# A change to a kernel

A Trainium2 kernel in raw Bass. Each change is traced through the code before it is run; then its result is given, and at the end why.

## The inputs

From the reference program:

~~~python
D_MODEL = 1024
BATCH = 1
SEQ = 256
DEPTH = 1
HEAD_DIM = D_MODEL // 16
N_FOX_HEADS = 8
N_MOBA_HEADS = 8
FOX_WIDTH = N_FOX_HEADS * HEAD_DIM
MOBA_WIDTH = N_MOBA_HEADS * HEAD_DIM
IN_COLS = 3 * FOX_WIDTH + N_FOX_HEADS + 3 * MOBA_WIDTH + 2 * D_MODEL
Q_BLOCK = 128
MOBA_BLOCK = 256
MOBA_TOPK = 3
MOBA_Q_CHUNK = 32
PEER_HEADS = 8
PEER_N_KEYS = 128
PEER_N_EXPERTS = PEER_N_KEYS * PEER_N_KEYS
PEER_TOPK = 16
PEER_QUERY_DIM = 256
PEER_HALF = PEER_QUERY_DIM // 2
PEER_TOKEN_CHUNK = 128
EPS = 1e-6
NEG = -1e30
kernel_name = "hybrid_fox_moba_peer_adaln_block"
_drawn_inputs = setup_inputs
def setup_inputs(seed: int = 0) -> dict:
    key = jax.random.key(seed)
    ks = jax.random.split(key, 20)
    D = D_MODEL
    nrm = lambda k, shape, s: jax.random.normal(k, shape, jnp.float32) * s
    return {
        "x": nrm(ks[0], (BATCH, SEQ, D), 1.0),
        "c": nrm(ks[1], (BATCH, D), 1.0),
        "w_ada": nrm(ks[2], (DEPTH, D, 6 * D), D ** -0.5),
        "b_ada": nrm(ks[3], (DEPTH, 6 * D), 0.02),
        "norm1_g": 1.0 + nrm(ks[4], (DEPTH, D), 0.05),
        "w_in": nrm(ks[5], (DEPTH, D, IN_COLS), D ** -0.5),
        "b_fgate": jnp.linspace(1.0, 4.0, N_FOX_HEADS, dtype=jnp.float32)[None, :] + nrm(ks[6], (DEPTH, N_FOX_HEADS), 0.1),
        "fox_q_g": 1.0 + nrm(ks[7], (DEPTH, HEAD_DIM), 0.05),
        "fox_k_g": 1.0 + nrm(ks[8], (DEPTH, HEAD_DIM), 0.05),
        "moba_q_g": 1.0 + nrm(ks[9], (DEPTH, HEAD_DIM), 0.05),
        "moba_k_g": 1.0 + nrm(ks[10], (DEPTH, HEAD_DIM), 0.05),
        "w_up_fox": nrm(ks[11], (DEPTH, FOX_WIDTH, D), FOX_WIDTH ** -0.5),
        "w_up_moba": nrm(ks[12], (DEPTH, MOBA_WIDTH, D), MOBA_WIDTH ** -0.5),
        "w_out": nrm(ks[13], (DEPTH, D, D), D ** -0.5),
        "norm2_g": 1.0 + nrm(ks[14], (DEPTH, D), 0.05),
        "w_peer_q": nrm(ks[15], (DEPTH, D, PEER_HEADS * PEER_QUERY_DIM), D ** -0.5),
        "peer_sub_keys": nrm(ks[16], (DEPTH, PEER_HEADS, 2, PEER_N_KEYS, PEER_HALF), PEER_HALF ** -0.5),
        "peer_u": nrm(ks[17], (DEPTH, PEER_N_EXPERTS, D), D ** -0.5),
        "peer_v": nrm(ks[18], (DEPTH, PEER_N_EXPERTS, D), (PEER_HEADS * PEER_TOPK) ** -0.5),
    }
def setup_inputs(seed=0):
    import zlib
    import numpy as np
    out = dict(_drawn_inputs(seed))
    spreads = {}
    factors = {'b_ada': 3.555,
     'norm1_g': 3.81,
     'fox_q_g': 8.0,
     'fox_k_g': 8.0,
     'moba_q_g': 8.0,
     'moba_k_g': 8.0,
     'norm2_g': 7.963}
    for name, (base, spread) in spreads.items():
        noise = np.random.default_rng([zlib.crc32(name.encode()), seed]).standard_normal(out[name].shape)
        drawn = base * np.exp(spread * noise) if base else spread * noise
        out[name] = jnp.asarray(drawn.astype(out[name].dtype))
    for name, factor in factors.items():
        out[name] = (out[name] * factor).astype(out[name].dtype)
    return out
~~~

## The kernel

This version passes the check below. Parts that the changes do not touch are left out, as marked.

~~~python
import math
from contextlib import ExitStack
import concourse.bass as bass
from concourse import mybir
F32 = mybir.dt.float32
F32R = mybir.dt.float32r
U32 = mybir.dt.uint32
I32 = mybir.dt.int32
ALU = mybir.AluOpType
ACT = mybir.ActivationFunctionType
AX_X = mybir.AxisListType.X
P = 128
EPS = 1e-6
NEG = -1e30
HD = 64
HEADS = 8
TOPK = 16
LISTS = 2 * HEADS
WIDE = 4
NARROW = 4
NCAND = WIDE * TOPK + (TOPK - WIDE) * NARROW
NW = 4
NHI = 6
NLO = 4
ND = 8
NB = 6
NS = 3
QA, VA, KA, QB, KB, VB = range(6)
QK = (QA, KA, QB, KB)
NZ_QKV = 6
LAG = 2
HEAD_PAIRS = HEADS // 2
LOW_ROW = 32
NZ = 10
NGATE = NZ - NZ_QKV
ADA = 12
ADA_FIRST = 4
ADA_PE = ((5, 6, 7), (5, 6, 7), (5, 6, 7), (3, 6, 7))
PLAIN = 4
MOD_ROW = (0, 2, 1, 4)
ADA_DURING = {QA: 4, KA: 5}
ITEMS = [(t, g, p) for t in range(2) for g in range(2) for p in range(HEAD_PAIRS)]
ALL_STEPS = len(ITEMS) + LAG + 1
ADA_LATE = {3: 6, 6: 7, 10: 8, 14: 9}
GATE2 = (10, 11)
ADA_LATE_FIRST = min(ADA_LATE.values())
ADA_STEP = (3, 3, 3, 2, 3, 2, 2, 2, 2, 2, 2, 2, 2, 3, 2, 2, 2, 2, 7)
GATE_STEP = (2, 2, 2, 2, 2, 3, 3, 2, 2, 1, 1, 2, 1, 1, 1, 2, 2, 1, 0)
PAIRS = TOPK // 2
OUT_PARTS = (((0, 512), (512, 256), (768, 256)), ((0, 512), (512, 512)))
OUT_BLOCKS = [(n, k) for half in range(2) for n in range(2) for k in range(4 * half, 4 * half + 4)]
NO = 6
O_AHEAD = 4
EARLY = 8
ROWS = 2 * HEADS * TOPK
SPLIT = 2
ALONE = 4
Y_PARTS = [[slice(0, 512), slice(512, 1024)], [slice(0, 512), slice(512, 768), slice(768, 1024)]]
LAST_PART = (1, 2)
def y_parts_before(t):
    return sum(len(parts) for parts in Y_PARTS[:t])
GROUPS = [[(0, 1), (1, 1), (2, 2), (4, 2), (6, 2)], [(0, 2), (2, 2), (4, 2), (6, 2)]]
SLOT = {
    "h2T1": 2,
    "queries": ((None, 1, 3, 5, 13, 16, 25, 28), (7, 10, 19, 22, 31, 34, 37, 40)),
    "keys": ((None, 2, 6, 18, 30), (42, 50, 58, 70)),
    "pairs": ((None, 2, 8, 20, 32), (44, 52, 60, 72)),
    "experts": ((None, 3, 10, 22, 34), (46, 54, 62, 74)),
}
NORM2_ROOT = 1
BUFFERS = [("R2a", 0), ("R2b", 0), ("R3a", 0), ("R3b", 0), ("G", 0), ("R0a", 0), ("R0b", 0), ("R1a", 0),
           ("R1b", 0), ("W", 11), ("X", 12), ("V", 52), ("S", 53), ("E", 76), ("Ka", 88), ("Kb", 89)]
def plan_buffers():
    order, waiting = [], list(BUFFERS)
    fills, last, table = {}, {}, []
    for n in range(ROWS):
        while waiting and waiting[0][1] <= n:
            order.insert(0, waiting.pop(0)[0]) if n else order.append(waiting.pop(0)[0])
        name = order.pop(0)
        order.append(name)
        table.append((name, fills.get(name, 0), last.get(name)))
        fills[name] = fills.get(name, 0) + 1
        last[name] = n
    return table
def out_parts_before(t):
    return sum(len(parts) for parts in OUT_PARTS[:t])
def out_columns(t, q):
    first, width = OUT_PARTS[t][q]
    return slice(first, first + width)
def lay(behind, slot, stage):
    behind.setdefault(slot, []).append(stage)
def scored(t, m):
    if t == 0 and m < 2:
        return [m]
    return [m - 1, m] if m % 2 == 1 else []
def z_order(tiles):
    items = []
    behind = []
    for c in range(NZ_QKV):
        items += [("z", c, t) for t in range(tiles)]
        if c - 1 in ADA_DURING:
            items.append(("ada", ADA_DURING[c - 1]))
        if c == QA:
            items.append("f")
        if c == KB:
            items.append("Fcol")
    return items
def query_items(t, m):
    return [("qp", t, m)] + [("sc", t, m)] * (len(scored(t, m)) > 0)
def psum_plan(tiles):
# ... lines 111 to 128 left out
    for t in range(tiles):
        later += [(slot, 1, query_items(t, m)) for m, slot in enumerate(SLOT["queries"][t]) if slot is not None]
    for _, _, keys in sorted(later, key=lambda entry: entry[:2]):
        items += keys
    return {key: n for n, key in enumerate(items)}
def gate_blocks(u):
    return range(sum(GATE_STEP[:u]), sum(GATE_STEP[:u + 1]))
def block_kernel(nc, x, small, b_ada, b_fgate, norm2_g, ada_t, in_t, up_t, out_t, peer_t, keys_t, peer_uv, out):
    T, D = x.shape[1], x.shape[2]
    TILES = T // P
    KD = D // P
    HALF = D // 2
    NG = TILES * HEADS
    GW = HEADS * HD
# ... lines 143 to 146 left out
    assert TILES == 2 and KD == 8 and GW == 512 and NG * TOPK == ROWS
    chunks = [("ada", n) for n in range(ADA_FIRST)]
    chunks += [("z", QA), ("z", VA), ("ada", 4), ("z", KA), ("ada", 5), ("z", QB), ("z", KB), ("z", VB)]
    chunks += [("z", 6), ("ada", 6), ("z", 7), ("ada", 7), ("z", 8), ("ada", 8), ("ada", 9), ("z", 9), ("ada", 10), ("ada", 11)]
    chunks += [("up", 0), ("up", 1), ("out", 0), ("out", 1)]
    chunk_no = {key: n for n, key in enumerate(chunks)}
    assert [chunk_no[key] % NW for key in (("up", 0), ("up", 1), ("out", 0), ("out", 1))] == [2, 3, 0, 1]
    table = plan_buffers()
    with ExitStack() as ctx:
        def sb(name, shape, dt=F32):
            return ctx.enter_context(nc.sbuf_tensor(name, shape, dt))
        def sem(name):
            return ctx.enter_context(nc.semaphore(name))
        ring = sb("ring", [P, NW, KD, 512])
        kz = sb("kz", [P, 2, HEAD_PAIRS, 2, T])
        v_sb = sb("v_sb", [P, TILES, 2, GW])
        with ExitStack() as first:
            def sb_first(name, shape):
                return first.enter_context(nc.sbuf_tensor(name, shape, F32R))
# ... lines 166 to 188 left out
        qT = x_sb[:].rearrange("p t d -> p (t d)").rearrange("p (g a t) -> p g a t", g=2, t=T)
        tmp = sb("tmp", [P, 2, 512])
        xn_row1 = extra[:, 0:D]
        flat = score[:, 0:2, :, :].rearrange("p i a n -> p (i a n)")
        g2_row = flat[:, 0:D]
        qn = flat.rearrange("p (a n) -> p a n", n=512)
        sums_first = flat.rearrange("p (a n) -> p a n", a=2)
        cand = flat[:, 0:2 * NCAND].rearrange("p (h n) -> p h n", h=2)
        i16f = flat[:, 256:256 + 4 * TOPK].rearrange("p (l k) -> p l k", k=TOPK)
# ... lines 198 to 203 left out
        def out_hi(i):
            return hi_blocks[:, i % NO, :] if i % NO < 4 else w_hi[:, i % NO, :]
        def out_lo(i):
            return lo_blocks[:, i % NO, :] if i % NO < 4 else w_lo[:, i % NO - 4, :]
        def ada_sums(n):
            r, h = MOD_ROW[(n - ADA_FIRST) // 2], n % 2
            return rows[:, r, h * HALF:(h + 1) * HALF]
        yT = sb("yT", [P, TILES, 2, 4, P])
# ... lines 212 to 217 left out
        group_no = {(t, n): n + t * len(GROUPS[0]) for t in range(TILES) for n in range(len(GROUPS[t]))}
        silu = sb("silu", [P, KD])
        mod = sb("mod", [P, 16])
        a1 = sb("a1", [P, KD])
# ... lines 222 to 249 left out
        banks = [ctx.enter_context(nc.psum_tensor(f"bank{b}", [P, 512], F32)) for b in range(NB)]
        ps_y = ctx.enter_context(nc.psum_tensor("ps_y", [P, D], F32))
        K_flat = kz[:].rearrange("p g a j t -> p (g a j t)")
        K_rows = K_flat.rearrange("p (s d) -> p s d", d=2 * D)
        K_chunk = K_flat.rearrange("p (k n) -> p k n", n=512)
        ring_rows = ring[:].rearrange("p a k n -> p (a k n)").rearrange("p (s d) -> p s d", d=2 * D)
        places = {"V": v_sb[:].rearrange("p t g n -> p (t g n)"), "E": extra[:],
                  "G": gates[:, 1, :, :].rearrange("p a n -> p (a n)"),
# ... lines 258 to 260 left out
                  "Ka": K_rows[:, 0, :], "Kb": K_rows[:, 1, :]}
        for r in range(NW):
            places[f"R{r}a"] = ring_rows[:, 2 * r, :]
            places[f"R{r}b"] = ring_rows[:, 2 * r + 1, :]
        def uv_row(n):
            return places[table[n][0]]
        def u_row(n):
            return uv_row(n)[:, 0:D]
        def v_row(n):
            return uv_row(n)[:, D:2 * D]
        def sc_list(t, l):
            quarter = 2 if t == 0 and l >= 12 else l // 4
            return (4 * quarter + l % 4) * P
        halves = peer_uv.rearrange("r (a d) -> (r a) d", d=D)
        def blocks_of(place):
            return place.rearrange("p (k n) -> p k n", n=512)
        peer_runs = [[K_chunk], [blocks_of(places["V"]), blocks_of(spare[:])],
                     [blocks_of(extra[:]), blocks_of(yT[:, 0].rearrange("p g b n -> p (g b n)")),
                      blocks_of(fx[:].rearrange("p a n -> p (a n)")),
                      blocks_of(score[:, 2].rearrange("p j n -> p (j n)"))],
                     [blocks_of(sc[:, 12 * P:16 * P]), blocks_of(yT[:, 1].rearrange("p g b n -> p (g b n)")),
                      K_chunk[:, 0:5, :]]]
        peer_from = [[sum(run.shape[1] for run in runs[:r]) for r in range(len(runs) + 1)] for runs in peer_runs]
        def peer_block(m, k):
            return next(run[:, k - first, :] for run, first in zip(peer_runs[m], peer_from[m]) if k < first + run.shape[1])
        s_small = sem("small_loaded")
        s_bf = sem("forget_bias_loaded")
        s_x = sem("x_loaded")
        s_chunk = [sem(f"chunk_landed{n}") for n in range(NW)]
        s_peer = [sem(f"query_weights_landed{n}") for n in range(4)]
        s_keys = sem("sub_keys_landed")
        s_zero = sem("rows_zeroed")
        s_zero_f = sem("forget_rows_zeroed")
        s_zero_k = sem("other_heads_rows_of_keys_zeroed")
        s_bias = sem("ada_bias_rows_loaded")
        s_acc = sem("ada_partials_ready")
        s_ada_half = sem("first_half_of_chunk_landed")
        s_summed = sem("ada_partials_summed")
        s_mod_rows = sem("first_modulation_rows_copied")
        s_mod_cols = sem("first_modulation_columns_ready")
        s_a1 = sem("norm1_factors_ready")
        s_gate = sem("gate_product_ready")
        s_gz = sem("gate_logits_ready")
        s_sigmoid = sem("gate_ready")
        s_const = sem("constants_ready")
        s_pool = sem("pool_step")
        s_dve = sem("dve_step")
        s_item = sem("psum_item_ready")
        s_bank = [sem(f"bank_read{b}") for b in range(NB)]
        s_sig = sem("sigmoid_c_ready")
        s_silu = sem("silu_ready")
        s_wf_hi = sem("forget_weights_hi_ready")
        s_wf_lo = sem("forget_weights_lo_ready")
        s_sq = sem("squares_ready")
        s_var = sem("variance_ready")
        s_root = sem("root_ready")
# ... lines 317 to 363 left out
        def bank(key):
            if key in turned_no:
                n = turned_no[key] % 2
                return ps_y[:, n * 512:(n + 1) * 512]
            return banks[plan[key] % NB]
        def await_item(eng, key):
            if key in turned_no:
                eng.wait_ge(s_turned, turned_no[key] + 1)
            else:
                eng.wait_ge(s_item, plan[key] + 1)
        def read(ins, key):
            return ins.then_inc(s_turned_read if key in turned_no else s_bank[plan[key] % NB], 1)
        def await_read(eng, key):
            if key in turned_no:
                eng.wait_ge(s_turned_read, turned_no[key] + 1)
            else:
                eng.wait_ge(s_bank[plan[key] % NB], plan[key] // NB + 1)
        def await_chunk_read(eng, n):
            what, m = chunks[n]
            if what == "ada" and m < ADA_FIRST:
                eng.wait_ge(s_summed, m + 1)
            elif what == "ada":
                eng.wait_ge(s_acc, m + 1)
            elif m == QA:
                await_item(eng, ("z", QA, TILES - 1))
            else:
                eng.wait_ge(s_w_lo, (m + 1) * KD - PLAIN)
        def await_block(eng, j):
            n, k = j // KD, j % KD
            if k < KD - 1:
                eng.wait_ge(s_w_used, n * (KD - 1) + k + 1 - PLAIN)
            elif n < NZ_QKV:
                await_item(eng, ("z", n, TILES - 1))
            else:
                eng.wait_ge(s_gate, (n - NZ_QKV + 1) * TILES)
# ... lines 399 to 411 left out
        def gates_done(u):
            return [n // KD * TILES + t for n in gate_blocks(u) if n % KD == KD - 1 for t in range(TILES)]
        block = ctx.enter_context(nc.Block())
        @block.sync
        def _(sp):
            def chunk(n):
                what, m = chunks[n]
                if n >= NW:
                    await_chunk_read(sp, n - NW)
                dst = ring[:, n % NW, :, :]
                src = {"ada": ada_t, "z": in_t, "up": up_t, "out": out_t}[what][m]
                sp.dma_start(dst, src).then_inc(s_chunk[n % NW], 16)
            def peer_run(m, r):
                first, last = peer_from[m][r:r + 2]
                sp.dma_start(peer_runs[m][r], peer_t[m, :, first:last, :]).then_inc(s_peer[m], 16)
            sp.dma_start(sm[:], small).then_inc(s_small, 16)
            sp.dma_start(x_sb[:], x[0].rearrange("(t p) d -> p t d", p=P)).then_inc(s_x, 16)
            for n in range(ADA_FIRST - 1):
                chunk(n)
            n, part = ADA_FIRST - 1, KD // 2
            sp.dma_start(ring[:, n, 0:part, :], ada_t[n, :, 0:part, :]).then_inc(s_ada_half, 16)
            sp.dma_start(ring[:, n, part:KD, :], ada_t[n, :, part:KD, :]).then_inc(s_chunk[n], 16)
            sp.wait_ge(s_zero, 2)
            for r, at in zip(MOD_ROW, (2, 3, 4, 5)):
                sp.dma_start(rows[0:1, r, :], b_ada[0:1, at * D:(at + 1) * D]).then_inc(s_bias, 16)
            for n in range(ADA_FIRST, len(chunks) - 1):
                chunk(n)
            await_item(sp, ("PT",) + ITEMS[-1])
            sp.dma_start(g2_row, norm2_g[0].partition_broadcast(P)).then_inc(s_g2, 16)
            chunk(len(chunks) - 1)
            await_item(sp, ("S", 1, 1, HEAD_PAIRS - 1))
            sp.dma_start(x_sb[:], x[0].rearrange("(t p) d -> p t d", p=P)).then_inc(s_x, 16)
            peer_run(0, 0)
            await_item(sp, ("y", 1, 1, HEAD_PAIRS - 1))
            for r in range(2):
                peer_run(1, r)
            await_item(sp, ("up", 0, 1, 1))
            for r in range(1, 4):
                peer_run(2, r)
            await_item(sp, ("o", 0, len(OUT_PARTS[0]) - 1))
            sp.dma_start(skT[:], keys_t).then_inc(s_keys, 16)
            peer_run(2, 0)
            peer_run(3, 0)
            await_item(sp, ("up", 1, 1, 1))
            peer_run(3, 1)
            await_item(sp, ("qp", 1, 1))
            peer_run(3, 2)
            for t in range(TILES):
                for n, cut in enumerate(Y_PARTS[t]):
                    if (t, n) != LAST_PART:
                        sp.wait_ge(s_yrow, y_parts_before(t) + n + 1)
                        sp.dma_start(out[0, t * P:(t + 1) * P, cut], x_sb[:, t, cut]).then_inc(s_stored, 16)
            sp.wait_ge(s_stored, 16 * y_parts_before(TILES))
        @block.gpsimd
        def _(pool):
# ... lines 467 to 475 left out
            pool.iota(dist_i, pattern=[[-1, T]], base=P, channel_multiplier=1).then_inc(s_pool, 1)
            pool.iota(iota_i[:], pattern=[[1, TOPK]], base=0, channel_multiplier=0).then_inc(s_pool, 1)
            pool.wait_ge(s_pool, 6)
            pool.memset(fx[:], 0.0).then_inc(s_zero_f, 1)
            pool.memset(F_parts[:].bitcast(F32), 0.0).then_inc(s_zero_f, 1)
            pool.wait_ge(s_zero_f, 2)
            pool.affine_select(out=mask[:], in_=mask[:], compare_op=ALU.is_ge, fill=-NEG, base=P,
                               pattern=[[-1, T]], channel_multiplier=1).then_inc(s_const, 1)
            pool.affine_select(out=sel[:], in_=sel[:], compare_op=ALU.not_equal, fill=1.0, base=0,
                               pattern=[[-1, HEADS], [0, P]], channel_multiplier=1).then_inc(s_pool, 1)
            pool.wait_ge(s_pool, 7)
            pool.affine_select(out=sel[:], in_=sel[:], compare_op=ALU.not_equal, fill=1.0, base=-LOW_ROW,
                               pattern=[[-1, HEADS], [0, P]], channel_multiplier=1).then_inc(s_const, 1)
            pool.tensor_copy(dist[:], dist_i).then_inc(s_pool, 1)
            pool.tensor_copy(iota_f[:], iota_i[:]).then_inc(s_const, 1)
            pool.wait_ge(s_pool, 8)
            pool.affine_select(out=dist[:], in_=dist[:], compare_op=ALU.is_ge, fill=-NEG, base=P,
                               pattern=[[-1, T]], channel_multiplier=1).then_inc(s_const, 1)
            for n in range(ROWS):
                name, fills, held = table[n]
                if held is None:
                    await_first_use(pool, name)
                else:
                    pool.wait_ge(s_added, held + 1)
                if n == 0:
                    pool.wait_ge(s_eid, 1)
                elif n == EARLY:
                    pool.wait_ge(s_eid, 2)
                elif n % TOPK == 0:
                    pool.wait_ge(s_eid, n // TOPK + 2)
                if n >= ROWS - SPLIT:
                    late = n - ROWS + SPLIT
                    pool.wait_ge(s_late_id, 2)
                    pool.indirect_dma_start(
                        u_row(n), None, halves,
                        bass.IndirectOffsetOnAxis(ap=late_id[:, 0, late:late + 1], axis=0)).then_inc(s_uv[name], 16)
                    continue
                pool.indirect_dma_start(
                    uv_row(n), None, peer_uv,
                    bass.IndirectOffsetOnAxis(ap=eid[:, n:n + 1], axis=0)).then_inc(s_uv[name], 16)
            for late in range(SPLIT):
                pool.indirect_dma_start(
                    v_row(ROWS - SPLIT + late), None, halves,
                    bass.IndirectOffsetOnAxis(ap=late_id[:, 1, late:late + 1], axis=0)).then_inc(s_late_v[late], 16)
        @block.vector
        def _(dve):
            steps = [0]
            def link(ins):
                steps[0] += 1
                ins.then_inc(s_dve, 1)
                dve.wait_ge(s_dve, steps[0])
            roots = [0]
            def inverse_root(n, count):
                v, r, q, m = (nrm[:, j, 0:count] for j in range(4))
                roots[0] += 1
                dve.tensor_scalar(v, ss[:, 0:count], 1.0 / n, EPS, ALU.mult, ALU.add).then_inc(s_var, 1)
                dve.wait_ge(s_root, roots[0])
                link(dve.reciprocal(r, q))
                link(dve.tensor_tensor(m, r, r, ALU.mult))
                link(dve.tensor_tensor(m, m, v, ALU.mult))
                link(dve.tensor_scalar(m, m, -0.5, 1.5, ALU.mult, ALU.add))
                link(dve.tensor_tensor(v, r, m, ALU.mult))
            def partials(first, last):
                for j in range(first, last):
                    n, k = j // KD, j % KD
                    acc = ada_sums(n)
                    no = chunk_no["ada", n]
                    w = ring[:, no % NW, k, :]
                    if k == 0:
                        dve.wait_ge(s_chunk[no % NW], 16 * (no // NW + 1))
                    ins = dve.scalar_tensor_tensor(out=acc, in0=w, scalar=silu[:, k:k + 1], in1=acc,
                                                   op0=ALU.mult, op1=ALU.add)
                    if k < KD - 1:
                        link(ins)
                    else:
                        ins.then_inc(s_acc, 1)
            def low_parts(first, last):
                for j in range(first, min(last, NZ * KD)):
                    n, k = j // KD, j % KD
                    dve.wait_ge(s_w_hi, j + 1 - PLAIN)
                    if j >= PLAIN + NLO:
                        await_block(dve, j - NLO)
                    w = ring[:, chunk_no["z", n] % NW, k, :]
                    dve.tensor_tensor(w_lo[:, j % NLO, :], w, w_hi[:, j % NHI, :].bitcast(F32),
                                      ALU.subtract).then_inc(s_w_lo, 1)
            def partials_first(n):
                acc = sums_first[:, n % 2, :]
                dve.wait_ge(s_ada_half if n == ADA_FIRST - 1 else s_chunk[n], 16)
                if n >= 2:
                    dve.wait_ge(s_summed, n - 1)
                ins = dve.tensor_scalar(acc, ring[:, n, 0, :], silu[:, 0:1], None, ALU.mult)
                for k in range(1, KD):
                    if k in ADA_PE[n]:
                        continue
                    link(ins)
                    if n == ADA_FIRST - 1 and k >= KD // 2:
                        dve.wait_ge(s_chunk[n], 16)
                    ins = dve.scalar_tensor_tensor(out=acc, in0=ring[:, n, k, :], scalar=silu[:, k:k + 1],
                                                   in1=acc, op0=ALU.mult, op1=ALU.add)
                ins.then_inc(s_acc, 1)
            middle = slice(ADA_FIRST - 1, ADA_FIRST)
            link(dve.memset(pads, 0.0))
            link(dve.memset(pads[:, KD, middle], 1.0))
            dve.wait_ge(s_small, 16)
            dve.wait_ge(s_sig, 1)
            dve.tensor_tensor(silu[:], silu[:], cols[:, 0:KD], ALU.mult).then_inc(s_silu, 1)
            dve.wait_ge(s_silu, 1)
            dve.tensor_copy(pads[:, 0:KD, middle], silu[:].unsqueeze(2)).then_inc(s_silu, 1)
            dve.wait_ge(s_wf_hi, 1)
            dve.tensor_tensor(wf_lo[:], wf, wf_hi[:].bitcast(F32), ALU.subtract).then_inc(s_wf_lo, 1)
            for n in (0, 2):
                link(dve.tensor_scalar(gain[:, n:n + 1], gain[:, n:n + 1], -HD ** -0.5, None, ALU.mult))
            dve.wait_ge(s_sq, TILES)
            inverse_root(D, TILES)
            for t in range(TILES):
                dve.tensor_scalar(xn_row1 if t else wide, x_sb[:, t, :], nrm[:, 0, t:t + 1], None,
                                  ALU.mult).then_inc(s_xn, 1)
            for n in range(ADA_FIRST):
                partials_first(n)
            dve.wait_ge(s_mod_cols, 1)
            link(dve.tensor_tensor(mod[:].rearrange("p (n m) -> p n m", m=4),
                                   ps_y[:, 512:512 + 4 * ADA_FIRST].rearrange("p (m n) -> p n m", n=ADA_FIRST),
                                   cols[:, 24:24 + 4 * ADA_FIRST].rearrange("p (n m) -> p n m", m=4), ALU.add))
            dve.scalar_tensor_tensor(out=a1[:], in0=mod[:, 8:16], scalar=1.0, in1=cols[:, 8:16],
                                     op0=ALU.add, op1=ALU.mult).then_inc(s_a1, 1)
# ... lines 601 to 609 left out
            def h_low():
                for n in range(KD // 2):
                    cut = slice(2 * n, 2 * n + 2)
                    dve.wait_ge(s_h_hi, n + 1)
                    dve.tensor_tensor(hT_lo[:, cut, :], hT[:, cut, :], hT_hi[:, cut, :].bitcast(F32),
                                      ALU.subtract).then_inc(s_h_lo, 1)
            xs, a, b = fx[0:HEADS, 0, :], fx[0:HEADS, 1, :], f_spare
            def forget_logits():
                dve.wait_ge(s_bf, 16)
                dve.wait_ge(s_zero_f, 2)
                await_item(dve, "f")
                read(dve.tensor_scalar(xs, bank("f")[0:HEADS, 0:T], bf[:, 0:1], None, ALU.add), "f")
                await_read(dve, "f")
                link(dve.scalar_tensor_tensor(out=a, in0=xs, scalar=-1.0, in1=xs, op0=ALU.mult, op1=ALU.min))
                dve.tensor_scalar(xs, xs, 0.0, None, ALU.min).then_inc(s_fneg, 1)
                dve.wait_ge(s_fneg, 1)
            def forget_plus_one():
                dve.wait_ge(s_fexp, 1)
                dve.tensor_scalar(b, b, 1.0, None, ALU.add).then_inc(s_fone, 1)
            def forget_sums():
                dve.wait_ge(s_fln, 1)
                link(dve.tensor_tensor(xs, xs, a, ALU.subtract))
                link(dve.memset(b, 1.0))
                dve.tensor_tensor_scan(a, b, xs, 0.0, ALU.mult, ALU.add).then_inc(s_F, 1)
                dve.wait_ge(s_F_hi, 1)
                dve.tensor_tensor(F_parts[LOW_ROW:LOW_ROW + HEADS, :], a, F_parts[0:HEADS, :].bitcast(F32),
                                  ALU.subtract).then_inc(s_F_lo, 1)
            z_seen = [0]
            def norm_piece(c_, piece):
                first = QK.index(c_) * TILES
                if piece < TILES:
                    t = piece
                    dve.wait_ge(s_sq, TILES + first + t + 1)
                    link(dve.tensor_reduce(ss[:, t * HEADS:(t + 1) * HEADS],
                                           tmp[:, t, :].rearrange("p (h d) -> p h d", d=HD), AX_X, ALU.add))
                elif piece == TILES:
                    inverse_root(HD, TILES * HEADS)
# ... lines 647 to 659 left out
            for c_ in range(NZ_QKV):
                if c_ == QA:
                    h_low()
                    low_parts(PLAIN, KD)
# ... lines 664 to 683 left out
            def between(u):
                for n in (gate_blocks(u - 1) if u else ()):
                    j = NZ_QKV * KD + NLO + n
                    low_parts(j, j + 1)
                first = ADA_LATE_FIRST * KD + sum(ADA_STEP[:u])
                partials(first, first + ADA_STEP[u])
# ... lines 690 to 717 left out
            def norm2_scale():
                for n in (8, 9):
                    await_read(dve, ("ada", n))
                dve.wait_ge(s_g2, 16)
                dve.scalar_tensor_tensor(out=rows[:, 1, :], in0=rows[:, 1, :], scalar=1.0, in1=g2_row,
                                         op0=ALU.add, op1=ALU.mult).then_inc(s_norm2_row, 1)
                dve.wait_ge(s_norm2_row, 1)
# ... lines 725 to 737 left out
            def low_out(first, last):
                for i in range(first, last):
                    n, k = OUT_BLOCKS[i]
                    dve.wait_ge(s_o_hi, i + 1)
                    dve.tensor_tensor(out_lo(i), ring[:, chunk_no["out", n] % NW, k, :], out_hi(i).bitcast(F32),
                                      ALU.subtract).then_inc(s_o_lo, 1)
            def low_mix(h):
                key = ("mixT", 0, h)
                some = slice(4 * h, 4 * h + 4)
                dve.wait_ge(s_mix_hi, h + 1)
                read(dve.tensor_tensor(mix_lo[:, some, :], bank(key)[:].rearrange("p (a n) -> p a n", n=P),
                                       mix_hi[:, some, :].bitcast(F32), ALU.subtract), key)
            def out_sum(t, q):
                key = ("o", t, q)
                cut = out_columns(t, q)
                width = OUT_PARTS[t][q][1]
                product = tmp[:, q % 2, 0:width]
                await_item(dve, key)
                dve.wait_ge(s_x, 32)
                read(dve.tensor_tensor(product, bank(key)[:, 0:width], rows[:, 0, cut], ALU.mult), key)
                await_read(dve, key)
                dve.tensor_tensor(x_sb[:, t, cut], x_sb[:, t, cut], product, ALU.add).then_inc(s_x1, 1)
                dve.wait_ge(s_x1, out_parts_before(t) + q + 1)
            def gained(t, q):
                cut = out_columns(t, q)
                link(dve.tensor_tensor(h2[:, t, cut], x_sb[:, t, cut], rows[:, 1, cut], ALU.mult))
# ... lines 764 to 785 left out
            def out_part(t, q):
                out_sum(t, q)
                gained(t, q)
# ... lines 789 to 829 left out
            def choose_keys(t, n):
                h, nh = GROUPS[t][n]
                await_read(dve, ("sc", t, h + nh - 1))
                top16(lambda l: v16[:, 2 * h + l, :], lambda l: i16[:, 2 * h + l, :],
                      lambda l: sc[:, sc_list(t, 2 * h + l):sc_list(t, 2 * h + l) + P], 2 * nh, found=int(t == n == 0))
# ... lines 835 to 890 left out
            def part_ids():
                dve.wait_ge(s_eid, NG + 1)
                for part in range(2):
                    dve.tensor_scalar(late_id[:, part, :], eid[:, ROWS - SPLIT:ROWS], 2.0, float(part),
                                      ALU.mult, ALU.add).then_inc(s_late_id, 1)
            lay(behind, SLOT["experts"][TILES - 1][-1], part_ids)
            first_behind = {}
            def run(slot):
                for stage in behind.get(slot, ()):
                    stage()
            def dots(pair):
                for n in (2 * pair, 2 * pair + 1):
                    dve.wait_ge(s_uv[table[n][0]], 16 * (table[n][1] + 1))
                    at = n % (2 * TOPK)
                    dve.tensor_tensor_reduce(u_row(n), u_row(n), h2[:, n // P, :], 1.0, 0.0,
                                             ALU.mult, ALU.add, adot[:, at:at + 1]).then_inc(s_dot, 1)
            def finish(t):
                product = tmp[:].rearrange("p a n -> p (a n)")
                before = y_parts_before(t)
                for n, cut in enumerate(Y_PARTS[t]):
                    if t == 0 and n == 1:
                        dve.wait_ge(s_added, P)
                    else:
                        dve.wait_ge(s_y, t + min(n, 1) + 1)
                    dve.tensor_tensor(product[:, cut], ps_y[:, cut], rows[:, 4, cut], ALU.mult).then_inc(s_ytaken, 1)
                    dve.wait_ge(s_ytaken, before + n + 1)
                    dve.tensor_tensor(x_sb[:, t, cut], x_sb[:, t, cut], product[:, cut], ALU.add).then_inc(s_yrow, 1)
                dve.wait_ge(s_yrow, y_parts_before(t + 1))
# ... lines 919 to 954 left out
        def _(act):
            rooted = [0]
            def root(count):
                rooted[0] += 1
                act.wait_ge(s_var, rooted[0])
                act.activation(nrm[:, 2, 0:count], nrm[:, 0, 0:count], ACT.Sqrt).then_inc(s_root, 1)
            act.dma_start(bf[:], b_fgate.rearrange("a h -> h a")).then_inc(s_bf, 16)
            act.wait_ge(s_small, 16)
            act.activation(silu[:], cols[:, 0:KD], ACT.Sigmoid).then_inc(s_sig, 1)
            act.activation(wf_hi[:], wf, ACT.Copy).then_inc(s_wf_hi, 1)
            act.wait_ge(s_pool, 1)
# ... lines 966 to 972 left out
            act.activation(kz[:].rearrange("p g a j t -> p (g a j) t"),
                           fx[:, 0, :].unsqueeze(1).to_broadcast([P, 4 * HEAD_PAIRS, T]), ACT.Copy).then_inc(s_zero_k, 1)
            act.wait_ge(s_summed, ADA_FIRST)
            act.activation(mod_rows, ps_y[0:ADA_FIRST, 0:512], ACT.Copy).then_inc(s_mod_rows, 1)
            act.wait_ge(s_a1, 1)
            for k in range(KD):
# ... lines 979 to 985 left out
            def h_high():
                await_read(act, ("xT", 0, 1))
                await_read(act, ("xT", 1, 1))
                for n in range(KD // 2):
                    cut = slice(2 * n, 2 * n + 2)
                    act.activation(hT_hi[:, cut, :], hT[:, cut, :], ACT.Copy).then_inc(s_h_hi, 1)
            def round_weights(first, last):
                for j in range(first, min(last, NZ * KD)):
                    n, k = j // KD, j % KD
                    no = chunk_no["z", n]
                    if k == 0 or j == PLAIN:
                        act.wait_ge(s_chunk[no % NW], 16 * (no // NW + 1))
                    if j >= PLAIN + NHI:
                        await_block(act, j - NHI)
                    act.activation(w_hi[:, j % NHI, :], ring[:, no % NW, k, :], ACT.Copy).then_inc(s_w_hi, 1)
            def forget_exp():
                act.wait_ge(s_fneg, 1)
                act.activation(f_spare, fx[0:HEADS, 1, :], ACT.Exp).then_inc(s_fexp, 1)
            def forget_log():
                act.wait_ge(s_fone, 1)
                act.activation(fx[0:HEADS, 1, :], f_spare, ACT.Ln).then_inc(s_fln, 1)
            def forget_high():
                act.wait_ge(s_F, 1)
                act.activation(F_parts[0:HEADS, :], fx[0:HEADS, 1, :], ACT.Copy).then_inc(s_F_hi, 1)
# ... lines 1010 to 1026 left out
            def row_out(n):
                key = ("ada", n)
                await_item(act, key)
                read(act.activation(ada_sums(n), bank(key)[:], ACT.Copy), key)
            for c_ in range(NZ_QKV):
# ... lines 1032 to 1047 left out
                for t in range(TILES):
                    key = ("z", c_, t)
                    await_item(act, key)
                    if c_ in QK:
                        if qk >= 2:
                            await_read(act, qk_items[qk - 2])
                        act.activation(tmp[:, qk % 2, :], bank(key)[:], ACT.Square).then_inc(s_sq, 1)
                        qk += 1
                    else:
# ... lines 1057 to 1062 left out
            def between(u):
                for m in gates_done(u):
                    act.wait_ge(s_gate, m + 1)
                    act.activation(gates[:, m % TILES, m // TILES, :], ps_y[:, (m % 2) * 512:(m % 2 + 1) * 512],
                                   ACT.Copy).then_inc(s_gz, 1)
                for n in gate_blocks(u):
                    j = NZ_QKV * KD + NHI + n
                    round_weights(j, j + 1)
                if u in ADA_LATE:
                    row_out(ADA_LATE[u])
            def sigmoids(t):
                act.wait_ge(s_gz, 4 * TILES)
                for c_ in range(2):
                    for g in range(2):
                        z = gates[:, t, 2 * g + c_, :]
                        act.activation(z, z, ACT.Sigmoid).then_inc(s_sigmoid, 1)
# ... lines 1079 to 1112 left out
            def to_tT(t, name, h):
                key = (name, t, h)
                await_item(act, key)
                read(act.activation(tT[:, t, 4 * h:4 * h + 4, :],
                                    bank(key)[:].rearrange("p (a n) -> p a n", n=P), ACT.Copy), key)
            def squares(t, n):
                act.wait_ge(s_x1, out_parts_before(t) + n + 1)
                if t:
                    act.wait_ge(s_h2, 2)
                    act.wait_ge(s_sq4, out_parts_before(t) + n)
                cut = out_columns(t, n)
                squared = diag[:, 4:8, :] if t else diag[:, cut.start // P:cut.stop // P, :]
                act.activation(squared.rearrange("p a n -> p (a n)"), x_sb[:, t, cut], ACT.Square,
                               accum_out=sq4[:, n:n + 1]).then_inc(s_sq4, 1)
            def warm_root():
                act.activation(root_of_one[:], ones[:, 0:1], ACT.Sqrt).then_inc(s_warm, 1)
# ... lines 1129 to 1146 left out
            def choice(t, n):
                act.wait_ge(s_g0, group_no[t, n] + 1)
                h, nh = GROUPS[t][n]
                gt = g_sb[:, t * P + h * TOPK:t * P + (h + nh) * TOPK]
                act.activation(gt, gt, ACT.Exp).then_inc(s_g1, 1)
# ... lines 1152 to 1171 left out
            def expert_weights(pair):
                if pair >= NG * PAIRS - ALONE:
                    for n in (2 * pair, 2 * pair + 1):
                        weights_of((n,))
                else:
                    weights_of((2 * pair, 2 * pair + 1))
# ... lines 1178 to 1192 left out
            def run(slot):
                for stage in behind.get(slot, ()):
                    stage()
            def round_out(first, last):
                for i in range(first, last):
                    n, k = OUT_BLOCKS[i]
                    no = chunk_no["out", n]
                    act.wait_ge(s_chunk[no % NW], 16 * (no // NW + 1))
                    if i >= NO:
                        act.wait_ge(s_o_used, i - NO + 1)
                    act.activation(out_hi(i), ring[:, no % NW, k, :], ACT.Copy).then_inc(s_o_hi, 1)
            def high_mix(h):
                key = ("mixT", 0, h)
                await_item(act, key)
                act.activation(mix_hi[:, 4 * h:4 * h + 4, :], bank(key)[:].rearrange("p (a n) -> p a n", n=P),
                               ACT.Copy).then_inc(s_mix_hi, 1)
# ... lines 1209 to 1235 left out
        def _(pe):
            def fill(key):
                n = plan[key]
                if n >= NB:
                    pe.wait_ge(s_bank[n % NB], n // NB)
                return banks[n % NB]
            def done(ins):
                return ins.then_inc(s_item, 1)
            def chunk(key):
                n = chunk_no[key]
                pe.wait_ge(s_chunk[n % NW], 16 * (n // NW + 1))
                return ring[:, n % NW, :, :]
            def turn(key, srcs):
                b = fill(key)
                for j, src in enumerate(srcs):
                    ins = pe.transpose(b[:, j * P:(j + 1) * P], src, ident[:])
                done(ins)
            def ada_row(n):
                pe.wait_ge(s_acc, n + 1)
                done(pe.matmul(fill(("ada", n))[:], ones[:], ada_sums(n), start=True, stop=True))
            def ada_first(n):
                to = ps_y[0:ADA_FIRST, 0:512]
                mine = slice(ADA_FIRST - 1 - n, 2 * ADA_FIRST - 1 - n)
                pe.wait_ge(s_ada_half if n == ADA_FIRST - 1 else s_chunk[n], 16)
                for k in ADA_PE[n]:
                    if n == ADA_FIRST - 1 and k >= KD // 2:
                        pe.wait_ge(s_chunk[n], 16)
                    pe.matmul(to, pads[:, k, mine], ring[:, n, k, :], start=(n == 0 and k == ADA_PE[0][0]), stop=False)
                pe.wait_ge(s_acc, n + 1)
                pe.matmul(to, pads[:, KD, mine], sums_first[:, n % 2, :], start=False,
                          stop=(n == ADA_FIRST - 1)).then_inc(s_summed, 1)
            pe.wait_ge(s_const, 1)
            pe.wait_ge(s_silu, 2)
            for t in range(TILES):
                pe.wait_ge(s_xn, t + 1)
                row = xn_row1 if t else wide
                for h in range(2):
                    turn(("xT", t, h), [row[:, (4 * h + j) * P:(4 * h + j + 1) * P] for j in range(4)])
            for n in range(ADA_FIRST):
                ada_first(n)
            pe.wait_ge(s_mod_rows, 1)
            for m in range(4):
                ins = pe.transpose(ps_y[:, 512 + ADA_FIRST * m:512 + ADA_FIRST * (m + 1)],
                                   mod_rows[:, m * P:(m + 1) * P], ident[0:ADA_FIRST, 0:ADA_FIRST])
            ins.then_inc(s_mod_cols, 1)
            def h_ready(t, k):
                if k % 4 == 3:
                    await_read(pe, ("xT", t, k // 4))
                else:
                    pe.wait_ge((s_h, s_h1)[t], k // 4 * 3 + k % 4 + 1)
# ... lines 1286 to 1300 left out
            def turn_qk(c_):
                for t in range(TILES):
                    key = ("qkT", c_, t)
                    await_read(pe, ("z", c_, t))
                    n = turned_no[key]
                    if n >= 2:
                        pe.wait_ge(s_turned_read, n - 1)
                    for j in range(4):
                        ins = pe.transpose(bank(key)[:, j * P:(j + 1) * P], qn[:, n % 2, j * P:(j + 1) * P], ident[:])
                    ins.then_inc(s_turned, 1)
            for key in z_order(TILES):
# ... lines 1312 to 1316 left out
                        pe.matmul(b[0:HEADS, 0:T], wf_hi[:, k, :], hT_lo[:, k, :], start=False, stop=False)
                        ins = pe.matmul(b[0:HEADS, 0:T], wf_lo[:, k, :], hT_hi[:, k, :], start=False, stop=(k == KD - 1))
                    done(ins)
                elif key == "Fcol":
                    pe.wait_ge(s_F, 1)
                    b = fill(key)
                    for t in range(TILES):
                        ins = pe.transpose(b[:, t * HEADS:(t + 1) * HEADS], fx[0:HEADS, 1, t * P:(t + 1) * P],
                                           ident[0:HEADS, 0:HEADS])
                    done(ins)
                elif key[0] == "ada":
                    ada_row(key[1])
                elif key[0] == "z":
                    c_, t = key[1:]
                    if t:
                        continue
                    spots = [fill(("z", c_, t))[:] for t in range(TILES)]
                    if c_ == QA:
                        w = chunk(("z", c_))
                        for k in range(PLAIN):
                            for t in range(TILES):
                                h_ready(t, k)
                                pe.matmul(spots[t], hT[:, k, t * P:(t + 1) * P], w[:, k, :], start=(k == 0), stop=False)
                    for k in range(0 if c_ else PLAIN, KD):
                        if c_ - 1 in QK and k == KD - 1:
                            turn_qk(c_ - 1)
                        fast_block(c_ * KD + k, spots, s_item)
            def gate_block(n):
                j = NZ_QKV * KD + n
                if n == 0:
                    pe.wait_ge(s_turned_read, len(turned_no))
                elif n % KD == 0:
                    pe.wait_ge(s_gz, n // KD * TILES)
                fast_block(j, [ps_y[:, t * 512:(t + 1) * 512] for t in range(TILES)], s_gate)
            def between(u):
                if u in ADA_LATE:
                    ada_row(ADA_LATE[u])
                for j in gate_blocks(u):
                    gate_block(j)
            pe.wait_ge(s_const, 5)
            pe.wait_ge(s_zero_k, 1)
            def attention():
                for u in range(ALL_STEPS):
                    if u < len(ITEMS):
                        t, g, p = ITEMS[u]
                        nk = (t + 1) * P
                        if t == 0 and p == 0:
                            for n in range(TILES):
                                await_read(pe, ("qkT", (QA, QB)[g], n))
                                await_read(pe, ("qkT", (KA, KB)[g], n))
                                await_read(pe, ("z", (VA, VB)[g], n))
# ... lines 1368 to 1398 left out
            def turn_wide(t, h):
                pe.wait_ge(s_xn, TILES + 2 * t + h + 1)
                turn(("mixT", t, h), [wide[:, (4 * h + j) * P:(4 * h + j + 1) * P] for j in range(4)])
            def up(t, c_, g):
                await_read(pe, ("y", t, 0, 3))
                await_read(pe, ("y", t, 1, 3))
                w = chunk(("up", g)).rearrange("p (k a) n -> p k (a n)", a=2)
                b = fill(("up", t, c_, g))
                for k in range(4):
                    ins = pe.matmul(b[:], yT[:, t, g, k, :], w[:, k, c_ * 512:(c_ + 1) * 512],
                                    start=(k == 0), stop=(k == 3))
                done(ins)
            def out_products(i, q):
                n, k = OUT_BLOCKS[i]
                first, width = OUT_PARTS[0][q]
                cut = slice(first % 512, first % 512 + width)
                key = ("o", 0, q)
                b = bank(key) if k else fill(key)
                await_read(pe, ("mixT", 0, k // 4))
                pe.wait_ge(s_o_lo, i + 1)
                hi, lo = out_hi(i)[:, cut], out_lo(i)[:, cut]
                pe.matmul(b[:, 0:width], mix_hi[:, k, :], hi, start=(k == 0), stop=False)
                pe.matmul(b[:, 0:width], mix_lo[:, k, :], hi, start=False, stop=False)
                return pe.matmul(b[:, 0:width], mix_hi[:, k, :], lo, start=False, stop=(k == KD - 1))
# ... lines 1423 to 1436 left out
            def out_part(q):
                w = chunk(("out", q))
                key = ("o", 1, q)
                b = fill(key)
                for k in range(KD):
                    if k % 4 == 0:
                        await_read(pe, ("mixT", 1, k // 4))
                    ins = pe.matmul(b[:], tT[:, 1, k, :], w[:, k, :], start=(k == 0), stop=(k == KD - 1))
                done(ins)
            def turn_h2(t):
                for h in range(2):
                    pe.wait_ge(s_h2, 2 * t + h + 1)
                    turn(("h2T", t, h), [h2[:, t, (4 * h + j) * P:(4 * h + j + 1) * P] for j in range(4)])
# ... lines 1450 to 1476 left out
            def add_rows(pair):
                for n in (2 * pair, 2 * pair + 1):
                    first, last = n % P == 0, n % P == P - 1
                    pe.wait_ge(s_diag, n + 1)
                    for cut in Y_PARTS[0]:
                        ins = pe.matmul(ps_y[:, cut], diag[:, n % ND, :], v_row(n)[:, cut], start=first, stop=last)
                        if last and cut.start == 0:
                            ins.then_inc(s_y, 1)
                    ins.then_inc(s_added, 1)
            def add_last_rows():
                for cut in Y_PARTS[0]:
                    for n in range(ROWS - SPLIT, ROWS):
                        late = n - ROWS + SPLIT
                        if cut.start == 0:
                            pe.wait_ge(s_diag, n + 1)
                            pe.wait_ge(s_late_v[late], 16)
                        ins = pe.matmul(ps_y[:, cut], diag[:, n % ND, :], v_row(n)[:, cut],
                                        start=False, stop=n == ROWS - 1)
                    ins.then_inc(s_y, 1)
# ... lines 1496 to 1521 left out
_INS = ["x", "small", "b_ada", "b_fgate", "norm2_g", "ada_t", "in_t", "up_t", "out_t", "peer_t", "keys_t", "peer_uv"]
def kernel(**inputs):
# ... lines 1524 to 1529 left out
    def columns(v):
        return v.reshape(-1, 128).T
    def tiled(w, width):
        return w.reshape(w.shape[0] // 128, 128, w.shape[1] // width, width).transpose(2, 1, 0, 3)
# ... lines 1534 to 1538 left out
    gains = np.stack([np.tile(a[name][0], 2) for name in ("fox_q_g", "fox_k_g", "moba_q_g", "moba_k_g")], axis=1)
# ... lines 1540 to 1547 left out
        "in_t": tiled(w_z, 512),
# ... lines 1549 to 1554 left out
    for name in _INS:
        v = np.ascontiguousarray(data[name])
        arrays[f"in_{name}"] = v
        args.append(nc.dram_tensor(f"in_{name}", v.shape, mybir.dt.from_np(v.dtype), kind="ExternalInput").ap())
    out = nc.dram_tensor("out_y", inputs["x"].shape, F32, kind="ExternalOutput").ap()
# ... lines 1560 to 1563 left out
~~~

## The check

Each version is built for the chip and then run in the instruction-level simulator with its race detector on. The run must end, and the outputs must be finite and agree with the reference within bounds. A version can fail by a data race, a semaphore race, a deadlock, NaN or inf, wrong values, a read of memory that it has not written, or a refusal by the build. The simulator fills memory that was never written with NaN and refuses most reads of bytes that still belong to an earlier tile. The race detector takes semaphore waits and drains, with what follows from them, as order. Queue order serves between TensorE's matmuls and transposes, except in the row-tile case below; on another engine it does not order a compute instruction's write after an earlier compute instruction's read, whatever the distance. It also counts as data races, when nothing orders them, two engines on one PSUM bank and 32-partition quadrant, reads included; two matmuls from different row tiles of one tiling mode into one bank and quadrant; and two Pool instructions in which different Q7 cores both read or both write the same 16 partitions, the cores being counted from each operand's start partition. A wait on an engine's compute instruction covers its earlier compute instructions. Most reads of SBUF or PSUM bytes last written under another tensor's name are refused, padding included.

## Change 1, to the kernel above

~~~diff
--- before.py
+++ after.py
@@ -35,7 +35,9 @@
 NGATE = NZ - NZ_QKV
 ADA = 12
 ADA_FIRST = 4
-ADA_PE = ((5, 6, 7), (5, 6, 7), (5, 6, 7), (3, 6, 7))
+ADA_PE = ((6, 7), (6, 7), (5, 6, 7), (6, 7))
+ADA_POOL = 2
+BEGIN_STEPS = 3
 PLAIN = 4
 MOD_ROW = (0, 2, 1, 4)
 ADA_DURING = {QA: 4, KA: 5}
@@ -294,7 +296,9 @@
         s_zero_k = sem("other_heads_rows_of_keys_zeroed")
         s_bias = sem("ada_bias_rows_loaded")
         s_acc = sem("ada_partials_ready")
+        s_begun = sem("ada_partials_begun")
         s_ada_half = sem("first_half_of_chunk_landed")
+        s_qa_half = sem("first_half_of_first_projection_landed")
         s_summed = sem("ada_partials_summed")
         s_mod_rows = sem("first_modulation_rows_copied")
         s_mod_cols = sem("first_modulation_columns_ready")
@@ -434,7 +438,11 @@
             sp.wait_ge(s_zero, 2)
             for r, at in zip(MOD_ROW, (2, 3, 4, 5)):
                 sp.dma_start(rows[0:1, r, :], b_ada[0:1, at * D:(at + 1) * D]).then_inc(s_bias, 16)
-            for n in range(ADA_FIRST, len(chunks) - 1):
+            n = chunk_no["z", QA]
+            await_chunk_read(sp, n - NW)
+            sp.dma_start(ring[:, n % NW, 0:part, :], in_t[QA, :, 0:part, :]).then_inc(s_qa_half, 16)
+            sp.dma_start(ring[:, n % NW, part:KD, :], in_t[QA, :, part:KD, :]).then_inc(s_chunk[n % NW], 16)
+            for n in range(n + 1, len(chunks) - 1):
                 chunk(n)
             await_item(sp, ("PT",) + ITEMS[-1])
             sp.dma_start(g2_row, norm2_g[0].partition_broadcast(P)).then_inc(s_g2, 16)
@@ -491,6 +499,18 @@
             pool.wait_ge(s_pool, 8)
             pool.affine_select(out=dist[:], in_=dist[:], compare_op=ALU.is_ge, fill=-NEG, base=P,
                                pattern=[[-1, T]], channel_multiplier=1).then_inc(s_const, 1)
+            pool.wait_ge(s_silu, 1)
+            for n in range(ADA_FIRST):
+                acc = sums_first[:, n % 2, :]
+                pool.wait_ge(s_ada_half if n == ADA_FIRST - 1 else s_chunk[n], 16)
+                if n >= 2:
+                    pool.wait_ge(s_summed, n - 1)
+                pool.tensor_scalar(acc, ring[:, n, 0, :], silu[:, 0:1], None, ALU.mult).then_inc(s_begun, 1)
+                if n:
+                    pool.wait_ge(s_begun, BEGIN_STEPS * n)
+                pool.tensor_scalar(tmp[:, 0, :], ring[:, n, 1, :], silu[:, 1:2], None, ALU.mult).then_inc(s_begun, 1)
+                pool.wait_ge(s_begun, BEGIN_STEPS * n + 2)
+                pool.tensor_tensor(acc, acc, tmp[:, 0, :], ALU.add).then_inc(s_begun, 1)
             for n in range(ROWS):
                 name, fills, held = table[n]
                 if held is None:
@@ -560,14 +580,13 @@
                                       ALU.subtract).then_inc(s_w_lo, 1)
             def partials_first(n):
                 acc = sums_first[:, n % 2, :]
-                dve.wait_ge(s_ada_half if n == ADA_FIRST - 1 else s_chunk[n], 16)
-                if n >= 2:
-                    dve.wait_ge(s_summed, n - 1)
-                ins = dve.tensor_scalar(acc, ring[:, n, 0, :], silu[:, 0:1], None, ALU.mult)
-                for k in range(1, KD):
+                dve.wait_ge(s_begun, BEGIN_STEPS * (n + 1))
+                ins = None
+                for k in range(ADA_POOL, KD):
                     if k in ADA_PE[n]:
                         continue
-                    link(ins)
+                    if ins is not None:
+                        link(ins)
                     if n == ADA_FIRST - 1 and k >= KD // 2:
                         dve.wait_ge(s_chunk[n], 16)
                     ins = dve.scalar_tensor_tensor(out=acc, in0=ring[:, n, k, :], scalar=silu[:, k:k + 1],
@@ -1332,7 +1351,8 @@
                         continue
                     spots = [fill(("z", c_, t))[:] for t in range(TILES)]
                     if c_ == QA:
-                        w = chunk(("z", c_))
+                        pe.wait_ge(s_qa_half, 16)
+                        w = ring[:, chunk_no["z", c_] % NW, :, :]
                         for k in range(PLAIN):
                             for t in range(TILES):
                                 h_ready(t, k)
~~~

### Trace

**Step 1. Diff, hunk by hunk.**
- Constants: `ADA_PE` becomes (6,7), (6,7), (5,6,7), (6,7). `ADA_POOL = 2` and `BEGIN_STEPS = 3` are new.
- Semaphores: `s_begun` and `s_qa_half` are new.
- SP: chunk 4, `("z", QA)`, goes into ring slot 0 as two DMAs. k 0..3 signal `s_qa_half`, k 4..7 signal `s_chunk[0]`.
- Pool: four rounds over `sums_first[:, n % 2]`, `tmp[:, 0, :]`, ring k=0,1 and `silu`.
- DVE: `partials_first` starts at k=2 after `s_begun`. Its opening chunk and `s_summed` waits are gone.
- PE: the plain QA products wait on `s_qa_half` instead of `s_chunk[0]`.

**Step 2. Is each k summed exactly once?**
- n=0 and n=1: Pool 0,1; DVE 2,3,4,5; PE 6,7.
- n=2: Pool 0,1; DVE 2,3,4; PE 5,6,7.
- n=3: Pool 0,1; DVE 2,3,4,5; PE 6,7.

Eight blocks each time. `start=(n == 0 and k == ADA_PE[0][0])` is now true at k=6, the first matmul issued into the group. The later ones accumulate, and the last has n=3. The totals are complete.

**Step 3. Pool rounds by hand.**
- n=0: waits `s_silu` 1 and `s_chunk[0]` 16. It writes acc0 (`s_begun` 1) and tmp (2), waits for 2, then adds (3). The wait covers both inputs of the add.
- n=1: waits `s_chunk[1]` 16 and writes acc1 (4). `wait_ge(s_begun, 3)` stands before the tmp write (5). The earlier reader of tmp is the add numbered 3. Can increment 4 stand in for 3? An instruction on Pool completes only when all eight cores are done, and each core takes its share in order, so 4 cannot precede 3. The tmp write is ordered. The wait for 5 precedes the add (6).
- n=2: waits `s_summed` 1, then writes acc0 (7). `s_summed` 1 comes from the last matmul of `ada_first(0)`, which waited `s_acc` 1. DVE signals that after waiting `s_begun` 3, so Pool, DVE and PE have all finished with acc0.
- n=3: waits `s_ada_half` 16 and `s_summed` 2, and writes 10, 11, 12. It reads only k=0,1, inside the half that landed.

The Trainium skill's GPSIMD page warns that consecutive Pool instructions are no barrier between Q7 cores. Here every operand covers the same 128 partitions from 0, so each core meets only its own bytes, and the dependent pairs have waits anyway.

**Step 4. DVE after its waits were removed.**
`dve.wait_ge(s_begun, 3 * (n + 1))` gives 3, 6, 9, 12. Is the chunk wait lost? Pool waited for `s_chunk[n]` before its first increment of round n, so the landing follows transitively. Is `s_summed` lost for n=2? Pool waited for it before write 7, and DVE waits for 9.

For n=3, k=2 and 3 lie in the first half. At k=4, `n == ADA_FIRST - 1 and k >= KD // 2` restores the `s_chunk[3]` wait. `ins = None` skips `link` only before k=2. From k=3 onward each accumulation is linked, and `ins.then_inc(s_acc, 1)` finds a real instruction in every round, since k=2 is never in `ADA_PE`.

**Step 5. Can this cycle?**
Pool n=2 needs PE's sum 0. That needs DVE's partial 0, which needs Pool's round 0. PE's preceding xT transposes need `s_xn`, issued by DVE before `partials_first`. The constants PE needs are signalled by Pool above the new block, including the last `s_const`. Pool's gathers come later and feed only later phases. No cycle appears in the printed lines.

**Step 6. Slot 0 refill.**
n=4, so `await_chunk_read(sp, 0)` is `s_summed >= 1`. Through `s_acc` and `s_begun` this covers the Pool, DVE and PE reads of chunk 0. `part` is still 4. `range(n + 1, ...)` is evaluated with n=4 and continues at chunk 5, so nothing is skipped or repeated. `s_chunk[0]` goes 16 → 32 with the second half, as the later thresholds expect.

**Step 7. Readers of the QA chunk.**
PE reads `w[:, k, :]` for k 0..3 only, after `s_qa_half` 16, and one DMA alone increments that semaphore. ScalarE's `round_weights` waits at `j == PLAIN` for `s_chunk[0]` 32 and then reads k≥4. DVE's `low_parts(PLAIN, KD)` waits on `s_w_hi`, which follows that wait. `fast_block` is partly left out, but in the printed loop it begins at k=4.

Could chunk 8 overwrite slot 0 early? `await_item(("z", QA, 1))` follows all the products. The Trainium skill's DMA page says the full increment of 16 is what shows landed data; both halves have one of their own.

**Step 8. Legality.**
GpSimd gets SBUF operands only: ring, `silu`, score and tmp. `silu[:, 0:1]` is a per-partition scalar, as on DVE. No PSUM access is added. `sums_first` was already written by DVE and read by PE under the same view, and tmp is read only after Pool wrote it. Space grows by nothing.

**Step 9. Is tmp or score busy that early?**
Pool's block is ordered after `s_silu` 1, not after `s_sq` or `s_xn`. DVE formerly reached acc0 only after both. Does anything before it use these bytes?
- The printed DVE writes go to `nrm`, `wide` and `xn_row1` (in `extra`).
- The printed ScalarE writes are `silu`, `wf_hi` and `kz`.
- ScalarE's first square outputs stand in lines 966 to 972, left out, and so do the definitions of `wide` and `dist_i`. They are not guessed at.
- If `dist_i` shares these bytes, its reader incremented `s_pool` to 8, and Pool waited for that.

The later tmp writers are ScalarE's Squares of z. These follow z items, which follow `hT`, `a1`, `s_mod_cols` and all four sums, and therefore `s_begun` 12. `qn`, on the same bytes as `sums_first`, belongs to that later phase too. `mod_rows` follows `s_summed` 4. No printed conflict remains; the early junk output is the residual risk.

**Step 10. Lifetimes of silu.**
Pool's `s_silu` 1 is DVE's product. The second increment comes only after DVE waited for the first, so value 1 has one source. No printed line rewrites `silu` afterwards.

**Step 11. Weighing.**
No fault is met on the printed lines. The riskiest new access is Pool's early write of `tmp[:, 0, :]`. Between rounds `wait_ge(s_begun, BEGIN_STEPS * n)` closes it, and against the later squares the `s_begun` → `s_acc` → `s_summed` chain does. An unseen early user of tmp or score would make it a data race. The forecast is a pass, with that reserve.

Verdict before the run: it passes the check (chance of passing: 72 in 100).

### Result

The version passed the check.

## Why change 1 passed

A near version was refused by the build:

~~~text
ValueError: I-176: Engine Pool is invalid for TensorScalarPtr instruction. Must be DVE. A scalar_tensor_tensor runs only on the Vector engine (DVE), and the compiler refuses the program. Use nc.vector.scalar_tensor_tensor
  line 1577, in kernel: block_kernel(nc, *args, out)
  line 472, in block_kernel: @block.gpsimd
  line 509, in _: pool.scalar_tensor_tensor(out=acc, in0=ring[:, n, 1, :], scalar=silu[:, 1:2], in1=acc,
~~~

From that version to this one:

~~~diff
--- before.py
+++ after.py
@@ -38,4 +38,5 @@
 ADA_PE = ((6, 7), (6, 7), (5, 6, 7), (6, 7))
 ADA_POOL = 2
+BEGIN_STEPS = 3
 PLAIN = 4
 MOD_ROW = (0, 2, 1, 4)
@@ -506,7 +507,9 @@
                     pool.wait_ge(s_summed, n - 1)
                 pool.tensor_scalar(acc, ring[:, n, 0, :], silu[:, 0:1], None, ALU.mult).then_inc(s_begun, 1)
-                pool.wait_ge(s_begun, ADA_POOL * n + 1)
-                pool.scalar_tensor_tensor(out=acc, in0=ring[:, n, 1, :], scalar=silu[:, 1:2], in1=acc,
-                                          op0=ALU.mult, op1=ALU.add).then_inc(s_begun, 1)
+                if n:
+                    pool.wait_ge(s_begun, BEGIN_STEPS * n)
+                pool.tensor_scalar(tmp[:, 0, :], ring[:, n, 1, :], silu[:, 1:2], None, ALU.mult).then_inc(s_begun, 1)
+                pool.wait_ge(s_begun, BEGIN_STEPS * n + 2)
+                pool.tensor_tensor(acc, acc, tmp[:, 0, :], ALU.add).then_inc(s_begun, 1)
             for n in range(ROWS):
                 name, fills, held = table[n]
@@ -578,5 +581,5 @@
             def partials_first(n):
                 acc = sums_first[:, n % 2, :]
-                dve.wait_ge(s_begun, ADA_POOL * (n + 1))
+                dve.wait_ge(s_begun, BEGIN_STEPS * (n + 1))
                 ins = None
                 for k in range(ADA_POOL, KD):
~~~

The easiest place to break was the choice of instruction on Pool. The near version fused the second block as `pool.scalar_tensor_tensor(out=acc, ...)`, and the build refused it: "Engine Pool is invalid for TensorScalarPtr instruction. Must be DVE". That rule comes from the message. The GPSIMD skill page shows a `TENSOR_TENSOR` add there.

This version replaces the fused line by `pool.tensor_scalar(tmp[:, 0, :], ring[:, n, 1, :], silu[:, 1:2], None, ALU.mult)` and `pool.tensor_tensor(acc, acc, tmp[:, 0, :], ALU.add)`, which the build accepted.

The split adds a third increment per round and a scratch buffer. The add waits for 3n + 2, so both inputs are complete. The tmp write of rounds 1 to 3 waits for 3n, so the previous add has finished reading. DVE waits for `BEGIN_STEPS * (n + 1)`, that is 3, 6, 9, 12. With the old `ADA_POOL * (n + 1)` it would wait for 2 in round 0, before the add (not run). Reuse of the two sums is held by `pool.wait_ge(s_summed, n - 1)`.

On a chip. No chip run of this version is shown, and a pass in the simulator leaves that open.

The trace in hindsight. The forecast was right. Steps 3 and 4 decided the ordering. Step 8 named the operands' memories and "a per-partition scalar, as on DVE", but never tested whether each opcode may run on Pool, which is where the near version failed.

Step 4 is false for the last round: "Pool waited for `s_chunk[n]`" holds for n = 0 to 2; n = 3 waits `s_ada_half`, as step 3 says. Step 9 is false in two lists: "The printed DVE writes go to `nrm`, `wide` and `xn_row1`" omits `pads`, `silu`, `wf_lo` and `gain`; "The printed ScalarE writes are `silu`, `wf_hi` and `kz`" omits `nrm[:, 2, 0:count]` and `mod_rows` (which the step names only further down). Its sentence "The later tmp writers are ScalarE's Squares of z" is false too: DVE writes tmp as `product` in `out_sum` and in `finish`. Both come in later phases, so the ordering conclusion stands. Step 9 also rested on left-out lines; the pass settles its doubt about early users of tmp and score for the simulator. Step 7 left `fast_block` partly open.

To carry over. When elementwise work moves from DVE to Pool, check each instruction kind for that engine as well as its operands, since `scalar_tensor_tensor` runs only on DVE. If a fused step is split, recount every semaphore threshold and order the scratch buffer's reuse.
